# A change to a kernel

A Trainium2 kernel in raw Bass. Each change is traced through the code before it is run; then its result is given, and at the end why.

## The inputs

From the reference program:

~~~python
D_MODEL = 1024
BATCH = 1
SEQ = 512
DEPTH = 2
DEC_BATCH = 8
DEC_SEQ = 1
PAST_LEN = 2048
PAGE_SIZE = 128
N_MIXERS = 2
N_GMLP = (DEPTH + 1) // 2
N_ATT = DEPTH // 2
CHUNK = 128
GMLP_WIDTH = 2 * D_MODEL
GMLP_GROUPS = 8
GMLP_GROUP_DIM = GMLP_WIDTH // GMLP_GROUPS
N_HEADS = 16
HEAD_DIM = D_MODEL // N_HEADS
N_KV_HEADS = 4
GROUP = N_HEADS // N_KV_HEADS
IDX_HEADS = 8
IDX_DIM = 64
TOPK_MAX = 256
Q_BLOCK = 128
ROPE_THETA = 10000.0
IDX_SCALE = (IDX_DIM ** -0.5) * (IDX_HEADS ** -0.5)
ATT_SIZES = (N_HEADS * HEAD_DIM, N_KV_HEADS * HEAD_DIM, N_KV_HEADS * HEAD_DIM,
             IDX_HEADS * IDX_DIM, IDX_DIM, IDX_HEADS)
ATT_PROJ = sum(ATT_SIZES)
PEER_HEADS = 8
N_KEYS = 128
N_EXPERTS = N_KEYS * N_KEYS
PEER_TOPK = 16
PEER_KEY_DIM = 256
PEER_HALF = PEER_KEY_DIM // 2
PEER_BLOCK = 128
EPS = 1e-6
kernel_name = "gmlp_dsa_peer_hybrid_step"
~~~

The reference program's inputs, by name, type and shape:

~~~text
x_prompt: float32 [1, 512, 1024]
x_sample: float32 [8, 1, 1024]
cache_k: float32 [1, 160, 128, 4, 64]
cache_v: float32 [1, 160, 128, 4, 64]
cache_idx_k: float32 [1, 160, 128, 64]
page_table: int32 [8, 16]
norm_mix_g: float32 [2, 1024]
norm_ffn_g: float32 [2, 1024]
gmlp_w_in: float32 [1, 1024, 4096]
gmlp_v_g: float32 [1, 2048]
gmlp_w_s: float32 [1, 8, 128, 128]
gmlp_b_s: float32 [1, 8, 128]
gmlp_w_out: float32 [1, 2048, 1024]
att_w_in: float32 [1, 1024, 2120]
att_q_norm_g: float32 [1, 64]
att_k_norm_g: float32 [1, 64]
att_idx_k_norm_g: float32 [1, 64]
att_w_out: float32 [1, 1024, 1024]
peer_w_q: float32 [2, 1024, 2048]
peer_sub_k1: float32 [2, 128, 128]
peer_sub_k2: float32 [2, 128, 128]
peer_u: float32 [2, 16384, 1024]
peer_v: float32 [2, 16384, 1024]
~~~

## The kernel

This version passes the check below. Parts that the changes do not touch are left out, as marked.

~~~python
import math
from contextlib import ExitStack
import numpy as np
import concourse.bass as bass
from concourse import mybir
F32 = mybir.dt.float32
F32R = mybir.dt.float32r
BF16 = mybir.dt.bfloat16
U32 = mybir.dt.uint32
I32 = mybir.dt.int32
ALU = mybir.AluOpType
ACT = mybir.ActivationFunctionType
AX = mybir.AxisListType.X
P = 128
D = 1024
KC = D // P
TP, TS = 512, 8
T = TP + TS
HT = T // 2
NB = 5
BLOCK = [(b * P, P) for b in range(4)] + [(TP, TS)]
# ... lines 22 to 25 left out
NHEAD, NKV, HD, IH = 16, 4, 64, 8
PH, NK, TOPK = 8, 128, 16
HTN = 2 * PH
SLOTS = PH * TOPK
TG = 16
ND = 416
D0 = TP - ND
# ... lines 33 to 38 stand in the diff
RB = 4
GRP = 8
LOW = -3.0e38
# ... lines 42 to 58 left out
        self.at = 0
    def up(self, by=1):
        self.at = self.at + by
        return by
# ... lines 63 to 67 left out
PAST, PAGES, NPOOL = 2048, 16, 160
SK = PAST + 1
UNIT = 4
NU = PAGES // UNIT
UK = UNIT * P
# ... lines 73 to 75 left out
ITEMS = 4 * NHEAD
# ... lines 77 to 85 left out
def build(nc, a, outs, layers=2):
# ... lines 87 to 89 left out
    with es:
        def sem(name):
            return es.enter_context(nc.semaphore(name))
        START = 16512
        def at(name, shape, dt, offset):
            assert offset + int(np.prod(shape[1:])) * mybir.dt.size(dt) <= 212800, (name, offset)
            return nc.alloc_sbuf_tensor_at(name, shape, dt, offset=START + offset)
        place = [0]
# ... lines 98 to 110 left out
        ident = sb("ident", [P, P])
        ones = sb("ones", [P, P])
        gains = sb("gains", [P, 4, KC])
        iota = sb("iota", [P, P])
# ... lines 115 to 125 left out
            def take(name, shape, dt=F32):
                t = at(name, shape, dt, p[0])
                p[0] += (int(np.prod(shape[1:])) * mybir.dt.size(dt) + 31) // 32 * 32
                take.end = p[0]
                return t
            take.end = p[0]
            return take
        take = region()
# ... lines 134 to 152 left out
        take = region()
        qT = take("qT", [P, HTN, T])
        sc_at = take.end
# ... lines 156 to 164 stand in the diff
        topv = take("topv", [P, PH, TOPK])
# ... lines 166 to 172 stand in the diff
        keyiS = take("keyiS", [P, 2, TOPK], U32)
        keyfS = take("keyfS", [P, 2, TOPK])
        topvS = take("topvS", [P, 1, TOPK])
# ... lines 176 to 182 stand in the diff
        idxT = take("idxT", [P, 2, ND])
        gateT = take("gateT", [P, ND])
        y_tail = take.end
        gelu = take("gelu", [P, 2, ND])
        gates_at = take.end
        HG = TG // 2
# ... lines 189 to 195 left out
        expertS = take("expertS", [P, TOPK], U32)
        dots = take("dots", [P, NGR, TOPK])
        weights = take("weights", [P, NGR, TOPK])
# ... lines 199 to 208 stand in the diff
        assert take.end <= sc_at
        y_hi = [take("y_hi0", [P, GRP, ND], F32R), h_hi]
        y_lo = [take("y_lo0", [P, GRP, ND], F32R), h_lo]
        v_out = take("v_out", [P, D])
        assert take.end <= y_tail
        take = region(gates_at)
        abuf[1], gbuf[1] = take("abuf1", [P, GRP, ND]), take("gbuf1", [P, NG, GRP, TG])
        assert take.end <= gates_end
        take = region()
        kiT = take("kiT", [P, T])
# ... lines 219 to 221 left out
        kT2 = take("kT2", [P, NKV, T])
        vA = take("vA", [P, 2, T])
        v_tok = take("v_tok", [P, NB, 2 * P])
        qA = take("qA", [P, 8, T])
# ... lines 226 to 230 left out
        m8 = take("m8", [P, 3, 8])
        qiM = take("qiM", [P, TS * (HD + 8)])
# ... lines 233 to 252 left out
        take = region(max(after_tiles, again_take.end))
# ... lines 254 to 258 left out
        e64 = take("e64", [HD, TS])
        e8 = take("e8", [P, TS])
# ... lines 261 to 272 left out
        knew = take("knew", [P, 2, TS])
# ... lines 274 to 278 left out
        unit = [take(f"unit{r}", [P, UNIT, 2 * P + HD]) for r in range(4)]
        qM = take("qM", [P, 2, TS * (P + 16)])
        logits = take("logits", [P, SK])
        h_take = region(h_at)
        relu_s = h_take("relu_s", [HD, SK])
        score = h_take("score", [P, SK])
# ... lines 285 to 290 stand in the diff
        misc = es.enter_context(nc.psum_tensor("misc", [P, 4, 512], F32))
        act_d = [nc.dram_tensor(f"act_d{l}", [NK, P, ND], F32).ap() for l in range(2)]
        gate_d = [nc.dram_tensor(f"gate_d{l}", [NG, P, NK, TG], F32).ap() for l in range(2)]
        route_d = [nc.dram_tensor(f"route_d{l}", [D0, 3, PH, TOPK], F32).ap() for l in range(2)]
# ... lines 295 to 308 left out
        dve_step, act_step = sem("dve_step"), sem("act_step")
# ... lines 310 to 330 left out
        prep_done, prep_taken = sem("prep_done"), sem("prep_taken")
        idx_done, relu_done, idx_added = sem("idx_done"), sem("relu_done"), sem("idx_added")
# ... lines 333 to 338 stand in the diff
        exp_done, ptr_done, pT_done, pv_done = sem("exp_done"), sem("ptr_done"), sem("pT_done"), sem("pv_done")
        o_done, oT_done, oT_hi, oT_lo = sem("o_done"), sem("oT_done"), sem("oT_hi"), sem("oT_lo")
# ... lines 341 to 347 left out
        dest = {"ki": lambda j: kiT[:], "wi": lambda j: wiT[:], "qi": lambda j: qiT[:, j, :],
# ... lines 349 to 452 left out
        def _(pe):
# ... lines 454 to 552 left out
            def peer(l):
# ... lines 554 to 559 left out
                def s_only(count):
# ... lines 561 to 564 left out
                    first = done[0] + head
# ... lines 566 to 656 left out
            def attention():
# ... lines 658 to 689 left out
                for b in range(4):
                    pe.transpose(misc[:, 2, b * IH:(b + 1) * IH], wiT[0:IH, b * P:(b + 1) * P], ident[0:IH, 0:IH])
                pe.matmul(misc[0:HD, 3, 0:TS], sel8[:], wiT[0:IH, TP:T], start=True, stop=True).then_inc(prep_done, 1)
                pe.wait_ge(prep_taken, 1)
                def index_of(i):
                    b, h = 1 + i // IH, i % IH
                    p0 = (h % 2) * HD
                    if i >= 2:
# ... lines 698 to 714 stand in the diff
                    r = b % 4
                    if k < IH:
                        for i in range(3):
                            index_of(3 * k + i)
                    if b == 0 and u >= 2:
                        pe.wait_ge(s_relu_done, 2 * (u - 1))
                        pe.wait_ge(s_log_taken, u - 1)
                    pe.wait_ge(unit_loaded[r], 16 * UNIT * (2 * u + b // 4 + 1))
                    for half in range(2):
                        rows = slice(half * HD, (half + 1) * HD)
                        pe.matmul((acc[0:HD, 1, u % 2, 0:UK // 2] if half == 0 else misc[0:HD, u % 2, 0:UK // 2]
                                   ).rearrange("p (j x) -> p j x", j=UNIT),
                                  qiM[rows, b * HD:(b + 1) * HD], unit[r][rows, :, 2 * P:2 * P + HD],
                                  start=b == 0, stop=b == TS - 1)
                    for p in range(2):
                        last = pe.matmul(misc[:, 2 + u % 2, :].rearrange("p (j x) -> p j x", j=UNIT),
# ... lines 731 to 753 stand in the diff
                def turn_logits(k):
                    if k == 0:
                        pe.wait_ge(s_prob_done, 2)
                    if k >= 2:
                        pe.wait_ge(s_pT_done, k - 1)
                    if k < NU:
                        for j in range(UNIT):
                            g = k * UNIT + j
                            last = pe.transpose(misc[:, 2 + k % 2, j * P:(j + 1) * P], logits[:, g * P:(g + 1) * P],
                                                ident[:])
# ... lines 764 to 766 left out
                def s_values(k):
                    b, u = divmod(k, NU)
                    if k == 0:
                        pe.wait_ge(s_pT_done, NU + 1)
                    out = misc[b % 4 * 32:b % 4 * 32 + 32, 2, b // 4 * 2 * P:(b // 4 + 1) * 2 * P]
                    rows = slice(b // 2 * 32, b // 2 * 32 + 32)
                    pe.wait_ge(unit_loaded[u], 16 * UNIT * (2 * NU + b + 1))
                    for j in range(UNIT):
                        last = pe.matmul(out, pT_s[:, u * UNIT + j, rows], unit[u][:, j, 0:2 * P],
                                         start=u == 0 and j == 0, stop=False)
                    last.then_inc(unit_used, 1)
                    if u == NU - 1:
# ... lines 779 to 791 stand in the diff
                    pe.wait_ge(exp_done, i + 1)
                    if i >= 2:
# ... lines 794 to 796 left out
                    for k in range(b + 1):
                        last = pe.transpose(acc[:, 1, i % 2, k * P:(k + 1) * P], prob[i % 4][:, k * P:(k + 1) * P],
                                            ident[:])
                    last.then_inc(ptr_done, 1)
                def pv(i):
# ... lines 802 to 805 left out
                    for k in range(b + 1):
                        last = pe.matmul(misc[:, i % 2, 0:HD], probT[i % 2][:, k, :],
                                         v_tok[:, k, (h // 4) * HD:(h // 4 + 1) * HD], start=k == 0, stop=k == b)
                    last.then_inc(pv_done, 1)
                def block_output(b):
                    pe.wait_ge(o_done, NHEAD * (b + 1))
                    pe.wait_ge(pT_done, min(NHEAD * (b + 1) + 1, ITEMS))
                    for k in range(8):
                        last = pe.transpose(acc[:, 1, k // 4, (k % 4) * P:(k % 4 + 1) * P], o_tok[:, k * P:(k + 1) * P],
                                            ident[:])
                        if k % 4 == 3:
                            last.then_inc(oT_done, 1)
# ... lines 818 to 830 stand in the diff
                    for i in BESIDE[k]:
                        beside(i)
                for i in range(BESIDE[-1][-1] + 1, ITEMS + 4):
                    if TURN_AT <= i < TURN_AT + 3:
                        for k in range(2 * (i - TURN_AT), min(2 * (i - TURN_AT) + 2, NU + 1)):
# ... lines 836 to 857 left out
        def _(act):
# ... lines 859 to 862 left out
            def split(q, r, first=False):
# ... lines 864 to 866 left out
                act.activation(w_hi[r][:], raw[r][:], ACT.Copy).then_inc(hi_done, 1)
# ... lines 868 to 946 left out
            def peer(l):
# ... lines 948 to 963 left out
                def take_gates(half, cpar, hpar, w=HG):
                    for q in range(2):
                        act.wait_ge(gate_mm, half * 2 + q + 1)
                        t0 = hpar * HG + q * 4
# ... lines 968 to 992 left out
                for b, (t0, w) in enumerate(BLOCK[:NDB]):
# ... lines 994 to 1014 left out
                    lo = max(t0, D0)
# ... lines 1016 to 1067 left out
            def attention():
# ... lines 1069 to 1087 left out
                for s in range(20):
                    ahead(q0 + s // 4, s % 4)
                    if TILES[s][0] in NORMED:
                        act.wait_ge(traw_done, sum(k in ROPED for k, _ in TILES[:s]) + 1)
                        act.activation(sqh[s % 2][:].rearrange("p (h t) -> p h t", h=2), acc[:, s % 2, :, 0:HT],
# ... lines 1093 to 1097 left out
                load_unit(3)
                act.wait_ge(rope_done, 20)
                act.dma_start(outs["kT"], kT2[0:HD]).then_inc(kv_out, 16)
# ... lines 1101 to 1114 stand in the diff
                act.dma_start(behind[:], a["behind"].partition_broadcast(P)).then_inc(behind_loaded, 16)
                for k in range(STEPS):
                    if k < IH:
                        for i in range(3 * k, 3 * k + 3):
                            n = (2 + i // IH) * P
                            act.wait_ge(idx_done, i + 1)
# ... lines 1121 to 1142 stand in the diff
                                   accum_out=smx[:, 2:3]).then_inc(s_exp_done, 1)
                def take_turned_logits(k):
                    act.wait_ge(s_ptr_done, k + 1)
                    if k < NU:
                        act.activation(pT_s[:, 4 * k:4 * k + 4, :], misc[:, 2 + k % 2, :].rearrange(
                            "p (k t) -> p k t", t=P), ACT.Copy).then_inc(s_pT_done, 1)
                    else:
                        act.activation(pnewT[:], misc[0:TS, 2, 0:P], ACT.Copy).then_inc(s_pT_done, 1)
                def exp_of(i):
                    b = 3 - i // NHEAD
                    n = (b + 1) * P
                    act.wait_ge(nmx_done, i + 1)
                    act.activation(prob[i % 4][:, 0:n], prob[i % 4][:, 0:n], ACT.Exp, bias=nmx[:, i:i + 1],
                                   scale=HD ** -0.5, accum_out=psums[:, i:i + 1]).then_inc(exp_done, 1)
                def take_turned(i):
# ... lines 1158 to 1161 left out
                    act.activation(probT[i % 2][:, 0:b + 1, :], acc[:, 1, i % 2, 0:(b + 1) * P].rearrange(
                        "p (k t) -> p k t", t=P), ACT.Copy).then_inc(pT_done, 1)
                for i in range(ITEMS + 4):
# ... lines 1165 to 1169 left out
                    if i >= NHEAD + 3 and (i - 3) % NHEAD == 0:
                        p = (i - 3) // NHEAD - 1
                        b = 3 - p
                        for k in range(2):
                            act.wait_ge(oT_done, 2 * p + k + 1)
                            act.activation(h_hi[:, 4 * k:4 * k + 4, b * P:(b + 1) * P],
                                           acc[:, 1, k, :].rearrange("p (k t) -> p k t", t=P), ACT.Copy).then_inc(
# ... lines 1177 to 1182 left out
                act.activation(oS_tok[:], misc[:, 2, :], ACT.Copy).then_inc(oS_tok_done, 1)
# ... lines 1184 to 1207 left out
        def _(dve):
# ... lines 1209 to 1256 left out
            def mixed(f):
# ... lines 1258 to 1261 left out
                dve.tensor_tensor(mixb[:, par, 0:TP].rearrange("p (b t) -> p b t", b=4),
                                  misc[:, 2 * par, :].rearrange("p (b t) -> p b t", b=4),
                                  mbias[:, g, :].unsqueeze(1).to_broadcast([P, 4, P]), ALU.add).then_inc(mix_added, 1)
                dve.tensor_scalar(mixb[:, par, TP:T], misc[:, 2 * par + 1, 0:TS], mbias[:, g, 0:1], None,
                                  ALU.add).then_inc(mix_added, 1)
                dve.wait_ge(mix_added, 2 * (f + 1))
                dve.tensor_tensor(u[:, f, :], u[:, f, :], mixb[:, par, :], ALU.mult).then_inc(g_done, 1)
            for f in range(VT):
                n = BASE["u_in"] + f
                dve.wait_ge(slab_done, n + 1)
                dve.tensor_copy(halves(u[:, f, :]), acc[:, n % 2, :, 0:HT]).then_inc(acc_free_dve, 1)
# ... lines 1273 to 1279 left out
            for m in range(8):
                dve.wait_ge(slab_done, BASE["w_out"] + 2 * m + 2)
                dve.tensor_tensor(halves(x[:, m, :]), halves(x[:, m, :]), acc[:, m % 2, :, 0:HT], ALU.add).then_inc(
                    acc_free_dve, 1)
            norm(1)
            def q_tiles(l):
                with dve.Fori(0, HTN // 2, 1) as i:
                    for r in range(2):
                        dve.wait_ge(slab_done, i * 2 + (BASE[f"q{l}"] + r + 1))
                        dve.tensor_copy(halves(qT[:, bass.ds(i * 2 + r, 1), :].squeeze(1)),
                                        acc[:, r, :, 0:HT]).then_inc(acc_free_dve, 1)
            def top16(values, scratch, w, best, where, n, between):
                for k in range(n):
                    dve.max(best(k)[:, 0:8], values(k)).then_inc(dve_step, step.up())
                dve.wait_ge(dve_step, step.at)
                between()
                for k in range(n):
                    dve.max_index(where(k)[:, 0:8], best(k)[:, 0:8], values(k)).then_inc(dve_step, step.up())
                    dve.match_replace(scratch(k), best(k)[:, 0:8], values(k), LOW).then_inc(dve_step, step.up())
                dve.wait_ge(dve_step, step.at)
                between()
                for k in range(n):
                    dve.max(best(k)[:, 8:16], scratch(k)).then_inc(dve_step, step.up())
                dve.wait_ge(dve_step, step.at)
                between()
                for k in range(n):
# ... lines 1306 to 1346 stand in the diff
                dve.reciprocal(total[0:w, 1], total[0:w, 0]).then_inc(dve_step, step.up())
                dve.wait_ge(dve_step, step.at)
# ... lines 1349 to 1354 stand in the diff
                dve.tensor_copy(count_row, iota[:]).then_inc(dve_step, step.up())
                if B:
# ... lines 1357 to 1369 stand in the diff
            def group_rows(l, g):
                if g:
                    dve.wait_ge(h_rows_done, l * NGR + g)
                w, t0 = (TG, (g - 1) * TG) if g else (TS, TP)
                each = [P, KC, PH, w]
                dve.tensor_tensor(hS[:, :, 0:PH * w].rearrange("p c (h t) -> p c h t", h=PH),
                                  h_hi[:, :, t0:t0 + w].bitcast(F32).unsqueeze(2).to_broadcast(each),
                                  h_lo[:, :, t0:t0 + w].bitcast(F32).unsqueeze(2).to_broadcast(each),
                                  ALU.add).then_inc(hS_done, 1)
            def dot(l, i):
# ... lines 1380 to 1385 left out
                row = rows[u % RB][0:n].rearrange("p (k d) -> p k d", k=2)
                dve.tensor_tensor_reduce(out=row, in0=acc[0:n, 1], in1=row, scale=1.0, scalar=0.0, op0=ALU.mult,
                                         op1=ALU.add, accum_out=dots[0:n, g, k:k + 1]).then_inc(rows_used, 1)
                if k == 2 and g + 1 < NGR:
                    group_rows(l, g + 1)
            def value(l, i):
# ... lines 1392 to 1398 left out
                row = rows[u % RB][0:n].rearrange("p (k d) -> p k d", k=2)
                if k == 0:
                    dve.tensor_scalar(v_sum, row, weights[0:n, g, 0:1], None, ALU.mult).then_inc(rows_used, 1)
                else:
                    dve.wait_ge(rows_used, u)
                    dve.scalar_tensor_tensor(v_sum, row, weights[0:n, g, k:k + 1], v_sum, ALU.mult, ALU.add).then_inc(
                        rows_used, 1)
            def group_add(l, g):
                dve.wait_ge(s_y_done, l * NGR + g + 1)
                t0, w = ((g - 1) * TG, TG) if g else (TP, TS)
                dve.tensor_tensor(x[:, :, t0:t0 + w], x[:, :, t0:t0 + w],
                                  misc[:, 2, 0:KC * w].rearrange("p (c t) -> p c t", c=KC), ALU.add).then_inc(
# ... lines 1411 to 1420 left out
            def peer(l):
# ... lines 1422 to 1435 left out
                for b in range(NDB):
                    B = l * NDB + b
                    last_dot = done[0] + WINDOW_DOTS
                    def between():
                        if done[0] < last_dot:
                            next_dot()
# ... lines 1442 to 1508 left out
            def attention():
# ... lines 1510 to 1568 left out
                def diag(t, width):
                    return t.rearrange("p (b w) -> p b w", w=width)
# ... lines 1571 to 1595 left out
                def biased(i):
# ... lines 1597 to 1601 left out
                    dve.tensor_tensor_reduce(out=prob[i % 4][:, 0:n], in0=acc[:, 0, i % 2, 0:n], in1=idxs[:, b, 0:n],
                                             scale=1.0, scalar=LOW, op0=ALU.add, op1=ALU.max,
                                             accum_out=mx[:, i:i + 1]).then_inc(log_taken, 1)
# ... lines 1605 to 1634 left out
                def trials(values, at_least, wanted, k):
                    ordered(dve.tensor_scalar(passed[:], values, at_least, 0.0, ALU.is_ge, ALU.add,
                                              accum_out=count[:]))
# ... lines 1638 to 1642 left out
                def search():
# ... lines 1644 to 1662 left out
                    dve.scalar_tensor_tensor(tied[:], score[:], cutoff[:, 0:1], behind[:], ALU.is_equal,
                                             ALU.mult).then_inc(dve_step, step.up())
                    dve.wait_ge(dve_step, step.at)
                    ordered(dve.tensor_scalar(score[:], score[:], cutoff[:, 0:1], 0.0, ALU.is_gt, ALU.add,
                                              accum_out=count[:]))
# ... lines 1668 to 1676 left out
                for i in range(3 * IH):
                    b, h = 1 + i // IH, i % IH
                    n = (b + 1) * P
                    dve.wait_ge(relu_done, i + 1)
                    if h:
                        dve.wait_ge(idx_added, i)
                        dve.scalar_tensor_tensor(idxs[:, b, 0:n], relu[i % 2][:, 0:n], wi_tok[:, b, h:h + 1],
                                                 idxs[:, b, 0:n], ALU.mult, ALU.add).then_inc(idx_added, 1)
                    else:
                        dve.tensor_scalar(idxs[:, b, 0:n], relu[i % 2][:, 0:n], wi_tok[:, b, h:h + 1], None,
                                          ALU.mult).then_inc(idx_added, 1)
                dve.wait_ge(idx_added, 3 * IH)
                for b in range(1, 4):
                    diagonal = idxs[:, b, b * P:(b + 1) * P]
                    dve.tensor_tensor(diagonal, diagonal, cbias[:], ALU.add).then_inc(dve_step, step.up())
                dve.wait_ge(dve_step, step.at)
                for _ in range(KEEP_P // 8):
                    for b in range(1, 4):
                        dve.max(m8[:, b - 1, :], idxs[:, b, 0:(b + 1) * P]).then_inc(dve_step, step.up())
                    dve.wait_ge(dve_step, step.at)
                    for b in range(1, 4):
                        keys = idxs[:, b, 0:(b + 1) * P]
                        dve.match_replace(keys, m8[:, b - 1, :], keys, LOW).then_inc(dve_step, step.up())
                    dve.wait_ge(dve_step, step.at)
                for b in range(1, 4):
                    keys = idxs[:, b, 0:(b + 1) * P]
# ... lines 1703 to 1708 stand in the diff
                                         op0=ALU.add, op1=ALU.max, accum_out=smx[:, 0:1]).then_inc(
                    dve_step, step.up())
                dve.wait_ge(dve_step, step.at)
                dve.tensor_scalar(smx[:, 1:2], smx[:, 0:1], -(HD ** -0.5), None, ALU.mult).then_inc(s_max_done, 1)
                for i in BESIDE[-1]:
# ... lines 1714 to 1717 left out
                dve.tensor_scalar(logits[:], logits[:], smx[:, 3:4], None, ALU.mult).then_inc(s_prob_done, 1)
                dve.wait_ge(s_prob_done, 1)
                dve.tensor_scalar(pnew[:], e8[:], logits[:, PAST:SK], None, ALU.mult).then_inc(s_prob_done, 1)
# ... lines 1721 to 1723 left out
                dve.tensor_tensor(h_lo[:, :, TP:T], oS[:], h_hi[:, :, TP:T].bitcast(F32), ALU.subtract).then_inc(
                    oS_done, 1)
                for m in range(8):
                    dve.wait_ge(slab_done, BASE["ao"] + m + 1)
                    dve.tensor_tensor(halves(x[:, m, :]), halves(x[:, m, :]), acc[:, m % 2, :, 0:HT], ALU.add).then_inc(
# ... lines 1729 to 1739 left out
        def _(pool):
# ... lines 1741 to 1798 left out
            if layers == 2:
# ... lines 1800 to 1808 left out
                def scale(s):
# ... lines 1810 to 1845 left out
def att_slabs(i):
    w = np.asarray(i["att_w_in"])[0]
    q, k, v, qi, ki, wi = np.split(w, np.cumsum([NHEAD * HD, NKV * HD, NKV * HD, IH * HD, HD]), axis=1)
# ... lines 1849 to 1861 left out
def layout(i, layers=2):
# ... lines 1863 to 1875 left out
    keys = np.stack([np.asarray(i[n])[l].T for l in range(2) for n in ("peer_sub_k1", "peer_sub_k2")], 1)
# ... lines 1877 to 1927 left out
def kernel(**inputs):
# ... lines 1929 to 1940 left out
    ki = r["kiT_out"].T
    return (y[None, :TP], y[TP:, None], k[None, None, :TP], v[None, None, :TP], ki[None, None, :TP],
            k[None, TP:, None], v[None, TP:, None], ki[None, TP:, None], r["chunk_v_out"][None, :, None])
~~~

## The check

Each version is built for the chip and then run in the instruction-level simulator with its race detector on. The run must end, and the outputs must be finite and agree with the reference within bounds. A version can fail by a data race, a semaphore race, a deadlock, NaN or inf, wrong values, a read of memory that it has not written, or a refusal by the build. The simulator fills memory that was never written with NaN and refuses most reads of bytes that still belong to an earlier tile. The race detector takes semaphore waits and drains, with what follows from them, as order. Queue order serves between TensorE's matmuls and transposes, except in the row-tile case below; on another engine it does not order a compute instruction's write after an earlier compute instruction's read, whatever the distance. It also counts as data races, when nothing orders them, two engines on one PSUM bank and 32-partition quadrant, reads included; two matmuls from different row tiles of one tiling mode into one bank and quadrant; and two Pool instructions in which different Q7 cores both read or both write the same 16 partitions, the cores being counted from each operand's start partition. A wait on an engine's compute instruction covers its earlier compute instructions. Most reads of SBUF or PSUM bytes last written under another tensor's name are refused, padding included.

## Change 1, to the kernel above

~~~diff
--- before.py
+++ after.py
@@ -33,6 +33,8 @@
 NSG = D0 // TG
 NGR = NSG + 1
 NDOT = NGR * TOPK
+EDGE = 4
+PAIRS = EDGE * TOPK + (TOPK - EDGE) * EDGE
 NG = ND // TG
 NDB = TP // P
 SR = PH * TS
@@ -156,9 +158,8 @@
         sc = take("sc", [P, HTN, P])
         work_at = take.end
         work = take("work", [P, HTN, P])
-        cand = at("cand", [P, PH, TOPK, TOPK], F32, sc_at)
-        cwork = at("cwork", [P, PH, TOPK * TOPK], F32, work_at)
-        hot = at("hot", [P, PH, TOPK, TOPK], F32, work_at)
+        cand = at("cand", [P, PH, PAIRS], F32, sc_at)
+        cwork = at("cwork", [P, PH, PAIRS], F32, work_at)
         keyv = take("keyv", [P, HTN, TOPK])
         keyi = take("keyi", [P, HTN, TOPK], U32)
         keyf = take("keyf", [P, HTN, TOPK])
@@ -166,7 +167,7 @@
         topd = take("topd", [P, PH, TOPK])
         topp = take("topp", [P, PH, TOPK], U32)
         row = take("row", [P, 2, PH, TOPK], U32)
-        rowf = take("rowf", [P, 2, PH, TOPK])
+        rowf = at("rowf", [P, 5, PH, TOPK], F32, work_at + 4096)
         route = take("route", [P, 3, PH, TOPK])
         gsum = take("gsum", [P, 2, PH])
         keyvS = take("keyvS", [P, 2, TOPK])
@@ -176,7 +177,7 @@
         topdS = take("topdS", [P, 1, TOPK])
         toppS = take("toppS", [P, 1, TOPK], U32)
         rowS = take("rowS", [P, 2, 1, TOPK], U32)
-        rowfS = take("rowfS", [P, 2, 1, TOPK])
+        rowfS = take("rowfS", [P, 5, 1, TOPK])
         routeS = take("routeS", [P, 3, 1, TOPK])
         gsumS = take("gsumS", [P, 2, 1])
         qS = take("qS", [P, 2, SR])
@@ -199,10 +200,11 @@
         hS = at("hS", [P, KC, P], F32, ms_at)
         s_at = rms_at + (rms_at - ms_at)
         scS = at("scS", [P, 2, P], F32, s_at)
-        candS = at("candS", [P, 1, TOPK, TOPK], F32, s_at)
+        candS = at("candS", [P, 1, PAIRS], F32, s_at)
         workS = at("workS", [P, 2, P], F32, s_at + 1024)
-        cworkS = at("cworkS", [P, 1, TOPK * TOPK], F32, s_at + 1024)
-        hotS = at("hotS", [P, 1, TOPK, TOPK], F32, s_at + 1024)
+        cworkS = at("cworkS", [P, 1, PAIRS], F32, s_at + 1024)
+        placeS = at("placeS", [P, 2, 1, TOPK], F32, s_at + 1024)
+        pickS = at("pickS", [P, 2, 1, TOPK], F32, s_at + 1536)
         take = region()
         abuf, gbuf = [None] * 2, [None] * 2
         abuf[0], gbuf[0] = take("abuf0", [P, GRP, ND]), take("gbuf0", [P, NG, GRP, TG])
@@ -285,6 +287,8 @@
         behind = h_take("behind", [P, SK])
         wiB = h_take("wiB", [HD, TS, LANES])
         passed = h_take("passed", [P, SK], BF16)
+        qown = h_take("qown", [P, 2, P])
+        qiown = h_take("qiown", [P, HD])
         tied = at("tied", [P, SK], F32, h_at)
         assert h_take.end <= h_at + 2 * 4 * KC * T
         acc = es.enter_context(nc.psum_tensor("acc", [P, 2, 2, 512], F32))
@@ -333,6 +337,7 @@
         unit_loaded = [sem(f"unit_loaded{r}") for r in range(4)]
         unit_used = sem("unit_used")
         s_new_done, s_relu_done = sem("s_new_done"), sem("s_relu_done")
+        own_ready = sem("own_ready")
         s_score_done, s_score_taken = sem("s_score_done"), sem("s_score_taken")
         s_log_taken = sem("s_log_taken")
         log_done, log_taken, nmx_done = sem("log_done"), sem("log_taken"), sem("nmx_done")
@@ -698,17 +703,13 @@
                         pe.wait_ge(relu_done, i - 1)
                     pe.matmul(acc[:, 0, i % 2, 0:(b + 1) * P], qiT[p0:p0 + HD, h // 2, b * P:(b + 1) * P],
                               kiT[p0:p0 + HD, 0:(b + 1) * P], start=True, stop=True).then_inc(idx_done, 1)
-                def own_key(b):
-                    if b == 0:
-                        pe.wait_ge(s_relu_done, 2 * (NU - 1))
-                        pe.wait_ge(s_log_taken, NU - 1)
-                    pe.matmul(acc[0:HD, 1, 0, 0:1], qiM[0:HD, b * HD:(b + 1) * HD], kiT[0:HD, TP + b:TP + b + 1],
-                              start=b == 0, stop=b == TS - 1)
-                    for p in range(2):
-                        last = pe.matmul(misc[:, 2, 0:1], qM[:, p, b * P:(b + 1) * P], knew[:, p, b:b + 1],
-                                         start=b == 0 and p == 0, stop=b == TS - 1 and p == 1)
-                    if b == TS - 1:
-                        last.then_inc(s_new_done, 1)
+                def log_of(i):
+                    b, h = 3 - i // NHEAD, i % NHEAD
+                    p0 = (h % 2) * HD
+                    if i >= 2:
+                        pe.wait_ge(log_taken, i - 1)
+                    pe.matmul(acc[:, 0, i % 2, 0:(b + 1) * P], qA[p0:p0 + HD, h // 2, b * P:(b + 1) * P],
+                              kT2[p0:p0 + HD, h // 4, 0:(b + 1) * P], start=True, stop=True).then_inc(log_done, 1)
                 pe.wait_ge(qM_ready, 1)
                 for k in range(STEPS):
                     u, b = divmod(k, TS)
@@ -731,23 +732,38 @@
                                          qM[:, p, b * P:(b + 1) * P], unit[r][:, :, p * P:(p + 1) * P],
                                          start=b == 0 and p == 0, stop=b == TS - 1 and p == 1)
                     last.then_inc(unit_used, 1)
-                    if u == NU - 1 and b >= TS // 2:
-                        own_key(2 * b - TS)
-                        own_key(2 * b - TS + 1)
+                    if k == IH + 1:
+                        pe.wait_ge(relu_done, 3 * IH)
+                        for j in range(2):
+                            for t in range(4):
+                                last = pe.transpose(acc[:, 0, j, t * P:(t + 1) * P], vA[:, j, t * P:(t + 1) * P], ident[:])
+                        last.then_inc(prep_done, 1)
+                    if k == IH + 5:
+                        pe.wait_ge(prep_taken, 2)
+                        for j in range(2):
+                            last = pe.transpose(acc[0:TS, 0, 0, j * P:(j + 1) * P], vA[:, j, TP:T], ident[:])
+                        last.then_inc(prep_done, 1)
+                pe.wait_ge(s_relu_done, 2 * (NU - 1))
+                pe.wait_ge(s_log_taken, NU - 1)
+                pe.wait_ge(own_ready, 3)
+                pe.matmul(acc[0:HD, 1, 0, 0:TS], qiown[0:HD, :],
+                          kiT[0:HD, TP:T], start=True, stop=True)
+                for p in range(2):
+                    last = pe.matmul(misc[:, 2, 0:TS], qown[:, p, :],
+                                     knew[:, p, :], start=p == 0, stop=p == 1)
+                last.then_inc(s_new_done, 1)
                 for u in range(NU + 1):
                     n = UK if u < NU else 1
-                    pe.wait_ge(s_relu_done, 2 * NU + 1)
+                    pe.wait_ge(s_relu_done, 2 * (NU - 1) if u == 0 else 2 * NU if u < NU else 2 * NU + 1)
+                    if u == 1:
+                        pe.wait_ge(prep_taken, 3)
+                        log_of(0)
+                        log_of(1)
                     if u >= 2:
                         pe.wait_ge(s_score_taken, u - 1)
                     pe.matmul(misc[:, u % 2, 0:n], wiB[:].rearrange("p b j -> p (b j)"),
                               relu_s[:, u * UK:u * UK + n], start=True, stop=True).then_inc(s_score_done, 1)
                 pe.wait_ge(s_log_taken, NU + 1)
-                pe.wait_ge(relu_done, 3 * IH)
-                for j in range(2):
-                    for b, (t0, w) in enumerate(BLOCK):
-                        bank = misc[0:w, 2 + j, b * P:(b + 1) * P] if b < 4 else acc[0:w, 0, 0, j * P:(j + 1) * P]
-                        last = pe.transpose(bank, vA[:, j, t0:t0 + w], ident[:])
-                last.then_inc(prep_done, 1)
                 def digit_of(k):
                     pe.wait_ge(hit_ready, k + 1)
                     pe.matmul(misc[:, 3, 0:1], lane_sum[:], hit[:], start=True, stop=True).then_inc(digit_done, 1)
@@ -779,13 +795,6 @@
                         last = pe.matmul(out, pnewT[:, rows], v_tok[0:TS, 4, :], start=False, stop=True)
                         if b == TS - 1:
                             last.then_inc(s_pv_done, 1)
-                def log_of(i):
-                    b, h = 3 - i // NHEAD, i % NHEAD
-                    p0 = (h % 2) * HD
-                    if i >= 2:
-                        pe.wait_ge(log_taken, i - 1)
-                    pe.matmul(acc[:, 0, i % 2, 0:(b + 1) * P], qA[p0:p0 + HD, h // 2, b * P:(b + 1) * P],
-                              kT2[p0:p0 + HD, h // 4, 0:(b + 1) * P], start=True, stop=True).then_inc(log_done, 1)
                 def turn(i):
                     p, h = divmod(i, NHEAD)
                     b = 3 - p
@@ -818,13 +827,12 @@
                 def beside(i):
                     if i >= NHEAD + 3 and (i - 3) % NHEAD == 0:
                         block_output((i - 3) // NHEAD - 1)
-                    if i < ITEMS:
+                    if 2 <= i < ITEMS:
                         log_of(i)
                     if 2 <= i < ITEMS + 2:
                         turn(i - 2)
                     if 3 <= i < ITEMS + 3:
                         pv(i - 3)
-                pe.wait_ge(prep_taken, 2)
                 pe.wait_ge(s_score_taken, NU + 1)
                 for k in range(DIGITS):
                     digit_of(k)
@@ -1101,14 +1109,11 @@
                 act.dma_start(outs["vT"], vA[:]).then_inc(kv_out, 16)
                 act.dma_start(outs["kiT"], kiT[0:HD]).then_inc(kv_out, 16)
                 def take_products(u, n):
-                    if u < NU:
-                        keys = relu_s[:, u * UK:u * UK + n].rearrange("p (j h x) -> p j h x", j=UNIT, h=2)
-                        act.activation(keys[:, :, 0], acc[0:HD, 1, u % 2, 0:UK // 2].rearrange(
-                            "p (j x) -> p j x", j=UNIT), ACT.Relu).then_inc(s_relu_done, 1)
-                        act.activation(keys[:, :, 1], misc[0:HD, u % 2, 0:UK // 2].rearrange(
-                            "p (j x) -> p j x", j=UNIT), ACT.Relu).then_inc(s_relu_done, 1)
-                    else:
-                        act.activation(relu_s[:, PAST:SK], acc[0:HD, 1, 0, 0:n], ACT.Relu).then_inc(s_relu_done, 1)
+                    keys = relu_s[:, u * UK:u * UK + n].rearrange("p (j h x) -> p j h x", j=UNIT, h=2)
+                    act.activation(keys[:, :, 0], acc[0:HD, 1, u % 2, 0:UK // 2].rearrange(
+                        "p (j x) -> p j x", j=UNIT), ACT.Relu).then_inc(s_relu_done, 1)
+                    act.activation(keys[:, :, 1], misc[0:HD, u % 2, 0:UK // 2].rearrange(
+                        "p (j x) -> p j x", j=UNIT), ACT.Relu).then_inc(s_relu_done, 1)
                     act.activation(logits[:, u * UK:u * UK + n], misc[:, 2 + (u % 2), 0:n], ACT.Copy).then_inc(
                         s_log_taken, 1)
                 act.wait_ge(slab_done, base + 20)
@@ -1121,22 +1126,22 @@
                             if i >= 2:
                                 act.wait_ge(idx_added, i - 1)
                             act.activation(relu[i % 2][:, 0:n], acc[:, 0, i % 2, 0:n], ACT.Relu).then_inc(relu_done, 1)
+                    if k == IH + 2:
+                        act.wait_ge(prep_done, 2)
+                        act.activation(v_tok[:, 0:4, :].rearrange("p b (j f) -> p j b f", j=2),
+                                       acc[:, 0].rearrange("p j (b f) -> p j b f", b=4), ACT.Copy).then_inc(prep_taken, 1)
+                    if k == IH + 6:
+                        act.wait_ge(prep_done, 3)
+                        act.activation(v_tok[0:TS, 4, :], acc[0:TS, 0, 0, 0:2 * P], ACT.Copy).then_inc(prep_taken, 1)
                     if k % TS == TS - 1:
                         act.wait_ge(unit_used, 4 + k + 1)
                         take_products(k // TS, UK)
                     if k % 2 == 0 and 2 <= k and k + 3 < STEPS:
                         load_unit(k + 3)
-                act.wait_ge(s_new_done, 1)
-                take_products(NU, 1)
                 for u in range(NU + 1):
                     n = UK if u < NU else 1
                     act.wait_ge(s_score_done, u + 1)
                     act.activation(score[:, u * UK:u * UK + n], misc[:, u % 2, 0:n], ACT.Copy).then_inc(s_score_taken, 1)
-                act.wait_ge(prep_done, 2)
-                act.activation(v_tok[:, 0:4, :].rearrange("p b (j f) -> p j b f", j=2),
-                               misc[:, 2:4, :].rearrange("p j (b f) -> p j b f", b=4), ACT.Copy).then_inc(act_step,
-                                                                                                          step.up())
-                act.activation(v_tok[0:TS, 4, :], acc[0:TS, 0, 0, 0:2 * P], ACT.Copy).then_inc(prep_taken, 1)
                 def exp_logits():
                     act.wait_ge(s_max_done, 1)
                     act.activation(logits[:], logits[:], ACT.Exp, bias=smx[:, 1:2], scale=HD ** -0.5,
@@ -1306,41 +1311,56 @@
                     dve.max_index(where(k)[:, 8:16], best(k)[:, 8:16], scratch(k)).then_inc(dve_step, step.up())
                 dve.wait_ge(dve_step, step.at)
                 between()
-            def chosen(w, heads, values, scratch, kv, ki, kf, sums, sums2, tv, tp, td, rw, rwf, pick, out, exp_in,
-                       between):
+            def chosen(w, heads, values, scratch, kv, ki, kf, sums, sums2, tv, tp, td, rw, rwf, place, pick, out,
+                       exp_in, between):
                 top16(lambda k: values[0:w, k, :], lambda k: scratch[0:w, k, :], w, lambda k: kv[0:w, k, :],
                       lambda k: ki[0:w, k, :], 2 * heads, between)
-                dve.tensor_copy(kf[0:w], ki[0:w]).then_inc(dve_step, step.up())
+                dve.tensor_copy(kf[0:w].rearrange("p (s h) k -> p s h k", s=2),
+                                ki[0:w].rearrange("p (h s) k -> p s h k", s=2)).then_inc(dve_step, step.up())
                 best = kv[0:w].rearrange("p (h s) k -> p s h k", s=2)
-                dve.tensor_tensor(sums[0:w], best[:, 0].unsqueeze(3).to_broadcast([w, heads, TOPK, TOPK]),
-                                  best[:, 1].unsqueeze(2).to_broadcast([w, heads, TOPK, TOPK]), ALU.add).then_inc(
-                    dve_step, step.up())
+                for lo, hi, n, first in ((0, EDGE, TOPK, 0), (EDGE, TOPK, EDGE, EDGE * TOPK)):
+                    each = [w, heads, hi - lo, n]
+                    dve.tensor_tensor(sums[0:w, :, first:first + (hi - lo) * n].rearrange("p h (a b) -> p h a b", b=n),
+                                      best[:, 0, :, lo:hi].unsqueeze(3).to_broadcast(each),
+                                      best[:, 1, :, 0:n].unsqueeze(2).to_broadcast(each), ALU.add).then_inc(
+                        dve_step, step.up())
                 dve.wait_ge(dve_step, step.at)
-                top16(lambda k: sums[0:w, k].rearrange("p a b -> p (a b)"), lambda k: sums2[0:w, k, :], w,
+                top16(lambda k: sums[0:w, k, :], lambda k: sums2[0:w, k, :], w,
                       lambda k: tv[0:w, k, :], lambda k: tp[0:w, k, :], heads, between)
                 dve.tensor_tensor(td[0:w], tv[0:w], tv[0:w, :, 0:1].to_broadcast([w, heads, TOPK]),
                                   ALU.subtract).then_inc(exp_in, 1)
                 dve.tensor_scalar(rw[0:w, 0], tp[0:w], 4, None, ALU.logical_shift_right).then_inc(dve_step, step.up())
-                dve.tensor_scalar(rw[0:w, 1], tp[0:w], 15, None, ALU.bitwise_and).then_inc(dve_step, step.up())
+                dve.tensor_scalar(rw[0:w, 1], tp[0:w], 2, None, ALU.logical_shift_right).then_inc(dve_step, step.up())
+                dve.tensor_copy(rwf[0:w, 2], tp[0:w]).then_inc(dve_step, step.up())
                 dve.wait_ge(dve_step, step.at)
-                dve.tensor_copy(rwf[0:w], rw[0:w]).then_inc(dve_step, step.up())
+                dve.tensor_copy(rwf[0:w, 0:2], rw[0:w]).then_inc(dve_step, step.up())
                 dve.wait_ge(dve_step, step.at)
-                numbers = kf[0:w].rearrange("p (h s) k -> p s h k", s=2)
-                for s in range(2):
-                    dve.tensor_tensor(pick[0:w].rearrange("p h k a -> p (h k) a"),
-                                      rwf[0:w, s].rearrange("p h k -> p (h k)").unsqueeze(2).to_broadcast(
-                                          [w, heads * TOPK, TOPK]),
-                                      iota[0:w, 0:TOPK].unsqueeze(1).to_broadcast([w, heads * TOPK, TOPK]),
-                                      ALU.is_equal).then_inc(dve_step, step.up())
+                dve.scalar_tensor_tensor(rwf[0:w, 3], rwf[0:w, 1], float(-(TOPK - EDGE)), rwf[0:w, 0], ALU.add,
+                                         ALU.max).then_inc(dve_step, step.up())
+                dve.wait_ge(dve_step, step.at)
+                dve.tensor_copy(place[0:w, 0], rwf[0:w, 3]).then_inc(dve_step, step.up())
+                dve.scalar_tensor_tensor(rwf[0:w, 0], rwf[0:w, 3], float(-TOPK), rwf[0:w, 2], ALU.mult,
+                                         ALU.add).then_inc(dve_step, step.up())
+                dve.scalar_tensor_tensor(rwf[0:w, 1], rwf[0:w, 3], float(-EDGE), rwf[0:w, 2], ALU.mult,
+                                         ALU.add).then_inc(dve_step, step.up())
+                dve.wait_ge(dve_step, step.at)
+                dve.scalar_tensor_tensor(place[0:w, 1], rwf[0:w, 1], float(-EDGE * (TOPK - EDGE)), rwf[0:w, 0], ALU.add,
+                                         ALU.max).then_inc(dve_step, step.up())
+                dve.wait_ge(dve_step, step.at)
+                between()
+                both = [w, 2 * heads, TOPK]
+                flat = lambda t: t.rearrange("p s h k -> p (s h) k")
+                for k in range(TOPK):
+                    to = flat(pick[0:w] if k else out[0:w, 0:2])
+                    dve.scalar_tensor_tensor(to, flat(place[0:w]), float(k), kf[0:w, :, k:k + 1].to_broadcast(both),
+                                             ALU.is_equal, ALU.mult).then_inc(dve_step, step.up())
                     dve.wait_ge(dve_step, step.at)
-                    dve.tensor_tensor(pick[0:w], pick[0:w],
-                                      numbers[:, s].unsqueeze(2).to_broadcast([w, heads, TOPK, TOPK]),
-                                      ALU.mult).then_inc(dve_step, step.up())
-                    dve.wait_ge(dve_step, step.at)
-                    between()
-                    dve.tensor_reduce(out[0:w, s], pick[0:w], AX, ALU.add).then_inc(dve_step, step.up())
-                    dve.wait_ge(dve_step, step.at)
-                    between()
+                    if k:
+                        dve.tensor_tensor(out[0:w, 0:2], pick[0:w], out[0:w, 0:2], ALU.add).then_inc(dve_step, step.up())
+                        dve.wait_ge(dve_step, step.at)
+                    if k % 6 == 5:
+                        between()
+                between()
             def shares(w, heads, out, total):
                 dve.tensor_reduce(total[0:w, 0], out[0:w, 2], AX, ALU.add).then_inc(dve_step, step.up())
                 dve.wait_ge(dve_step, step.at)
@@ -1349,6 +1369,8 @@
                 return dve.tensor_tensor(out[0:w, 2], out[0:w, 2],
                                          total[0:w, 1].unsqueeze(2).to_broadcast([w, heads, TOPK]), ALU.mult)
             count_row = misc[:, 3, 0:P]
+            place = misc[:, 3, P:P + 2 * SLOTS].rearrange("p (s h k) -> p s h k", s=2, h=PH)
+            pick = misc[:, 2, 0:2 * SLOTS].rearrange("p (s h k) -> p s h k", s=2, h=PH)
             def routing(l, b, between):
                 B = l * NDB + b
                 dve.wait_ge(score_taken, 4 * (B + 1))
@@ -1357,13 +1379,13 @@
                     dve.wait_ge(routeT_done, B)
                 if b == 1:
                     dve.wait_ge(route_stored, 16 * (l + 1))
-                chosen(P, PH, sc, work, keyv, keyi, keyf, cand, cwork, topv, topp, topd, row, rowf, hot, route,
+                chosen(P, PH, sc, work, keyv, keyi, keyf, cand, cwork, topv, topp, topd, row, rowf, place, pick, route,
                        gate_exp_in, between)
                 dve.wait_ge(gate_exp_done, B + 1)
                 shares(P, PH, route, gsum).then_inc(route_done, 1)
             def sample_routing(l):
                 dve.wait_ge(s_sc_taken, l + 1)
-                chosen(SR, 1, scS, workS, keyvS, keyiS, keyfS, candS, cworkS, topvS, toppS, topdS, rowS, rowfS, hotS,
+                chosen(SR, 1, scS, workS, keyvS, keyiS, keyfS, candS, cworkS, topvS, toppS, topdS, rowS, rowfS, placeS, pickS,
                        routeS, s_gate_in, lambda: None)
                 dve.scalar_tensor_tensor(expertS[0:SR], routeS[0:SR, 0, 0], float(NK), routeS[0:SR, 1, 0], ALU.mult,
                                          ALU.add).then_inc(expertS_done, 1)
@@ -1703,6 +1725,19 @@
                     dve.tensor_scalar(keys, keys, LOW, OUT, ALU.not_equal, ALU.mult).then_inc(dve_step, step.up())
                 dve.tensor_copy(idxs[:, 0, 0:P], cbias[:]).then_inc(dve_step, step.up())
                 dve.wait_ge(dve_step, step.at)
+                dve.tensor_copy(qiown[0:HD].rearrange("p (b w) -> p b w", w=IH),
+                                diag(qiM[0:HD], HD + 8)[:, :, 0:IH]).then_inc(own_ready, 1)
+                for p in range(2):
+                    dve.tensor_copy(qown[:, p, :].rearrange("p (b w) -> p b w", w=NHEAD),
+                                    diag(qM[:, p, :], P + 16)[:, :, 0:NHEAD]).then_inc(own_ready, 1)
+                dve.wait_ge(s_new_done, 1)
+                dve.tensor_tensor_reduce(out=m8[0:HD, 0, :], in0=acc[0:HD, 1, 0, 0:TS], in1=e64[:], scale=1.0, scalar=0.0,
+                                         op0=ALU.mult, op1=ALU.add, accum_out=m8[0:HD, 1, 0:1]).then_inc(
+                    dve_step, step.up())
+                dve.tensor_tensor_reduce(out=m8[:, 2, :], in0=misc[:, 2, 0:TS], in1=e8[:], scale=1.0, scalar=0.0,
+                                         op0=ALU.mult, op1=ALU.add, accum_out=logits[:, PAST:SK]).then_inc(s_log_taken, 1)
+                dve.wait_ge(dve_step, step.at)
+                dve.tensor_scalar(relu_s[:, PAST:SK], m8[0:HD, 1, 0:1], 0.0, None, ALU.max).then_inc(s_relu_done, 1)
                 search()
                 dve.wait_ge(s_log_taken, NU + 1)
                 dve.tensor_tensor_reduce(out=logits[:], in0=logits[:], in1=score[:], scale=1.0, scalar=LOW,
~~~

### Trace

1. Hunks in diff order.
   - Constants: `EDGE = 4`, `PAIRS` = 64 + 48 = 112.
   - SBUF: `cand` and `cwork` narrow to 112, `hot` goes, and `rowf` moves to `work_at + 4096` with five planes. `rowfS` grows, and `candS`, `cworkS`, `placeS`, `pickS` sit at `s_at`. `qown` and `qiown` join the h region.
   - Semaphore `own_ready` is added.
   - PE: `own_key` goes, `log_of` moves up, v transposes move to k = 9 and 13 in `acc[:, 0]`. The own-key products become three matmuls, and the waits of the score loop change. `beside` skips i < 2.
   - ACT: `take_products` loses its u = NU branch, and the v copies move to k = 10 and 14.
   - DVE: `chosen` is rewritten with `place` in misc bank 3 and `pick` in misc bank 2. The own key's diagonal, relu and logit move to DVE, which now increments `s_log_taken` and `s_relu_done`.

2. Are 112 candidates enough? With both lists sorted, pair (a, b) has at least (a+1)(b+1) - 1 pairs no worse. For a >= 4 and b >= 4 that is at least 24, so dropping it costs no top-16 value.

3. Decoding of a position p uses a = max((p>>2) - 12, p>>4). p = 0 gives max(-12, 0) = 0; p = 59 gives max(2, 3) = 3; p = 64 gives 4; p = 111 gives max(15, 6) = 15. Then b = max(p - 4a - 48, p - 16a): p = 59 gives max(-1, 11) = 11; p = 64 gives max(0, 0) = 0; p = 111 gives max(3, -129) = 3. All are right.

4. The lookup loop: `kf` is stored as (s h), matching `flat(place)`. k = 0 writes `out[0:w, 0:2]`, k = 1 writes `pick` and adds it, and k = 15 ends the sum. A wait on `dve_step` follows every write. `place` and `pick` are never two PSUM inputs of one instruction: the partners `kf` and `out` are in SBUF. Both PSUM tiles are F32, a legal write. `between()` runs 8 times in two `top16` calls, once before the loop, after k = 5 and 11, and at the end: 12, as the old 8 + 4.

5. Aliases. `cwork` takes 8 * 112 * 4 = 3584 bytes, below 4096; `rowf` ends at 4096 + 2560 = 6656 of the 8192 bytes of `work`. `cworkS` ends at 1024 + 448 = 1472, and `placeS` overlays it only after `top16` has waited. `pickS` lies at 1536 to 1664 and is written at k = 1 before it is read. Each read finds its own tensor's data.

6. Who else touches misc banks 2 and 3 during routing? The PE and ACT lines of `peer` are left out, so this stays open and carries no finding.

7. h region. `relu_s`, `score` and `behind` take 8224 bytes each, 24672 in all. `wiB` takes 512 if LANES is 16 (8 * 16 = the 128 output rows), `passed` 4128, `qown` 1024, `qiown` 256. The sum is 30592, within 33280.

8. The v transposes. PE at k = 9 waits `relu_done` 24, so `acc[:, 0]` is free. ACT copies at k = 10 after `prep_done` 2; PE at k = 13 waits `prep_taken` 2, and ACT at k = 14 waits `prep_done` 3. Could loads block this? ACT issues units 11 and 13 at k = 8 and 10, and PE needs neither before k = 9 is done. No cycle forms. `log_of(0)` follows `prep_taken` 3, so banks acc(0,0) and acc(0,1) are clear.

9. Own-key operands. `diag(qiM[0:HD], 72)[:, :, 0:8]` gathers columns 72b to 72b+7, which are 64b + 8b, sample b's place in its block. `qown` does the same with 144 = 128 + 16. Three increments meet `own_ready` 3. DVE's reads follow the writes of qM and qiM through `qM_ready`, `idx_done` and `relu_done`. PE writes acc(1,0) and misc 2 after `s_relu_done` 6 and `s_log_taken` 3, which cover ACT's reads for u = 2. For u = 3 ACT reads acc(1,1), misc 1 and misc 3, so the banks differ.

10. `s_log_taken` now has two incrementers: ACT four times, DVE once. DVE's follows `s_new_done`, which PE gives after its wait for 3. Later waits are for `NU + 1` = 5, the sum of all increments, so none can be met by a partial set.

11. `s_relu_done` also has two: ACT gives 8 (two per u), DVE gives one with `dve.tensor_scalar(relu_s[:, PAST:SK], ...).then_inc(s_relu_done, 1)`. The score loop waits `2 * (NU - 1)` = 6 at u = 0, `2 * NU` = 8 at u = 1, 2, 3, and 9 at u = 4. Can 8 be met without ACT's eighth increment? The possible set is ACT's first seven plus DVE's one, 7 + 1 = 8.

12. Does any line order DVE's increment after ACT's eighth? DVE's path is `own_ready`, then PE's waits for 6 and 3, the own matmuls, `dve.wait_ge(s_new_done, 1)`, two reduces, `dve.wait_ge(dve_step, step.at)`, and the relu. PE's waits reach only ACT's u = 2 work. DVE waits `s_log_taken` 5 only after `search()`. ACT's `take_products(3)` waits `unit_used` 36, given by PE at k = 31, and is otherwise unconnected. The printed path contains no such order.

13. Is the early pass harmful? ACT's eighth increment belongs to the relu reading `misc[0:HD, 1, 0:UK // 2]`. PE at u = 1 writes `misc[:, 1, 0:512]`, the same bank and quadrants. At u = 3 PE reads `relu_s[:, 1536:2048]`, whose second halves that relu writes. The old loop waited 9 at every u, the sum of all increments; the new 8 is a count that different increments can meet. The Trainium skill's overview says each engine has its own instruction stream and they synchronize only through semaphores, so likely timing gives no order.

14. Remaining places. ACT's score copies follow its own `s_score_done` waits. `m8` is free after the waits of the top-key loop. At u = 4 the wait for 9 covers DVE's `relu_s` column. `beside` for i = 0, 1 finds `log_done` already given.

15. Weighing: the candidate arithmetic, layout and v schedule hold. Misc banks 2 and 3 in routing remain unproved. The traced fault is the wait for `s_relu_done` 8, open to ACT's seventh plus DVE's increment. The underlying PSUM and `relu_s` conflicts depend on ACT lagging, while the ambiguous count exists on every schedule. The forecast is a semaphore race at that wait.

Verdict before the run: it fails with a semaphore race (chance of passing: 8 in 100).

### Result

The version failed with a semaphore race.

~~~text
SemaphoreRace: DVE (I-30319) increments semaphore 198:s_relu_done from 8 to 9 and is not ordered after PE (I-12980)'s wait for it >= 8, which can be met by Activation (I-24208) (incremented it to 7), Activation (I-24209) (incremented it to 8) and also by Activation (I-24208) (incremented it to 7) and this update: on hardware the wait may pass after either.
~~~

## Trying a fix

Steps 11 to 13 found it: PE's wait for `s_relu_done` >= 8 can take Activation's 7 plus DVE's update, instead of Activation's eighth. DVE's increment needs order after that eighth; `s_log_taken` at `NU + 1`, a complete count including Activation's later fourth copy, supplies it.

~~~diff
--- before.py
+++ after.py
@@ -1738,4 +1738,5 @@
                                          op0=ALU.mult, op1=ALU.add, accum_out=logits[:, PAST:SK]).then_inc(s_log_taken, 1)
                 dve.wait_ge(dve_step, step.at)
+                dve.wait_ge(s_log_taken, NU + 1)
                 dve.tensor_scalar(relu_s[:, PAST:SK], m8[0:HD, 1, 0:1], 0.0, None, ALU.max).then_inc(s_relu_done, 1)
                 search()
~~~

`s_log_taken` reaches 5 only with ACT's four copies and DVE's own reduce. ACT's fourth copy follows both relus of u = 3, so DVE's relu increment comes after the eighth and 8 has one meaning. No cycle appears: ACT's last products need only PE's finished units, and DVE's fifth increment precedes the new wait. No total changes. The remaining risk is a hidden fault, chiefly misc banks 2 and 3 in routing, whose other users are left out. Chance of passing: 83 in 100.

The patched version passed the check.

The run confirms that DVE's wait removes the reported race; the patched version was not run on a chip. It cures the fault: DVE's increment now follows ACT's eighth. It gives up DVE's relu running beside ACT's u = 3 products, the logits copy included. Before the run the text said that DVE's increment "needs order after that eighth"; order after PE's waits for 8 would also serve. Another way (not run) is to let that relu increment `own_ready` in place of `s_relu_done`, with PE at u = NU waiting for `own_ready` 4 and `s_relu_done` 8. No run tested the other hunks alone.

## Why change 1 failed

A wait is sound if an increment that it did not count is ordered after the wait, or after the increments that it counted. The message states the first half. The detector accepts the second as well, and the patch uses it. Before the change ACT alone incremented `s_relu_done`, and the score loop waited for the total at every u.

A chip could be harmed (not run). Passing early, PE's u = 1 matmul writes `misc[:, 1, 0:n]` while ACT's last relu may still read `misc[0:HD, 1, 0:UK // 2]`. The Trainium skill's PSUM page says such a collision raises an error and can give the reader wrong data. It needs ACT to lag behind DVE's chain.

The trace in hindsight. The forecast before the first run was right, and steps 11 and 12 decided it.

Step 13 is false in offering "At u = 3 PE reads `relu_s[:, 1536:2048]`, whose second halves that relu writes" as a harm. `pe.wait_ge(s_score_taken, u - 1)` already waits for 1 at u = 2, and ACT gives that after all its relus. Of the two harms that step 13 names, the bank 1 overlap at u = 1 alone is open, so step 15's "`relu_s` conflicts" falls too.

Step 6 left misc banks 2 and 3 open, and step 9's write order for `qM` and `qiM` used left-out lines. The patched version keeps those parts, so the check accepts them.

To carry over. When a change leaves a semaphore with two incrementing engines and a wait for less than its total, count every set of increments that can meet the wait. For each increment that the wait does not mean to count, look for a line that orders it after that wait or after the increments that the wait does mean to count.
